# Rebalancing the mixer phase: the high/low split of the gated convolution output goes to GpSimd, and the Scalar engine's copies, squares and softmax steps are reordered

A Trainium2 kernel in raw Bass, reviewed for correctness before it was run.

## The reference

~~~python
import math
import jax, jax.numpy as jnp
from jax import lax
import numpy as np
D_MODEL = 1024
BATCH = 1
SEQ = 256
DEPTH = 1
CHUNK = 64
CONV_DIM = D_MODEL // 2
CONV_WIDTH = 3
ATTN_HEADS = 8
HEAD_DIM = 64
ATTN_DIM = ATTN_HEADS * HEAD_DIM
Q_BLOCK = 128
IN_SPLITS = (CONV_DIM, CONV_DIM, CONV_DIM, ATTN_DIM, ATTN_DIM, ATTN_DIM, ATTN_HEADS, D_MODEL, D_MODEL)
IN_COLS = sum(IN_SPLITS)
N_EXPERTS = 32
TOP_K = 4
D_FF = D_MODEL
SWIGLU_ALPHA = 1.702
SWIGLU_LIMIT = 7.0
ROUTE_BLOCK = 256
RMS_EPS = 1e-5
kernel_name = "hybrid_gated_conv_fox_moe_block"
def rmsnorm(x, g):
    xf = x.astype(jnp.float32)
    y = xf * lax.rsqrt(jnp.mean(xf * xf, axis=-1, keepdims=True) + RMS_EPS)
    return y.astype(x.dtype) * g
def split_cols(u):
    idx = np.cumsum(IN_SPLITS)[:-1].tolist()
    return jnp.split(u, idx, axis=-1)
def short_gated_conv(b_gate, c_gate, xc, conv_w):
    u = c_gate * xc
    S = u.shape[1]
    up = jnp.pad(u, ((0, 0), (CONV_WIDTH - 1, 0), (0, 0)))
    conv = sum(conv_w[j] * up[:, j:j + S] for j in range(CONV_WIDTH))
    return b_gate * conv
def forgetting_attention(q, k, v, logf):
    Bsz, S, H, Dh = q.shape
    nb = S // Q_BLOCK
    scale = 1.0 / math.sqrt(Dh)
    c = jnp.cumsum(logf, axis=1).transpose(0, 2, 1)
    kh = k.transpose(0, 2, 1, 3)
    vh = v.transpose(0, 2, 1, 3)
    qb = q.reshape(Bsz, nb, Q_BLOCK, H, Dh).transpose(1, 0, 3, 2, 4)
    cb = c.reshape(Bsz, H, nb, Q_BLOCK).transpose(2, 0, 1, 3)
    key_pos = jnp.arange(S)
    def block(args):
        qi, ci, i = args
        q_pos = i * Q_BLOCK + jnp.arange(Q_BLOCK)
        s = jnp.einsum('bhqd,bhkd->bhqk', qi, kh).astype(jnp.float32) * scale
        s = s + (ci[..., :, None] - c[:, :, None, :])
        s = jnp.where(key_pos[None, :] <= q_pos[:, None], s, -jnp.inf)
        p = jax.nn.softmax(s, axis=-1).astype(vh.dtype)
        return jnp.einsum('bhqk,bhkd->bhqd', p, vh)
    o = lax.map(block, (qb, cb, jnp.arange(nb)))
    return o.transpose(1, 0, 3, 2, 4).reshape(Bsz, S, H * Dh)
def moe_ffn(h, w_router, b_router, w_gate_up, b_gate_up, w_down, b_down):
    N, D = h.shape
    logits = (h @ w_router + b_router).astype(jnp.float32)
    top_val, top_idx = lax.top_k(logits, TOP_K)
    gates = jax.nn.softmax(top_val, axis=-1)
    M = N * TOP_K
    flat_e = top_idx.reshape(-1)
    flat_tok = (jnp.arange(M) // TOP_K).astype(jnp.int32)
    flat_w = gates.reshape(-1)
    order = jnp.argsort(flat_e, stable=True)
    sorted_e = flat_e[order]
    counts = jnp.bincount(flat_e, length=N_EXPERTS)
    padded = ((counts + ROUTE_BLOCK - 1) // ROUTE_BLOCK) * ROUTE_BLOCK
    start = jnp.cumsum(counts) - counts
    pend = jnp.cumsum(padded)
    pstart = pend - padded
    dest = pstart[sorted_e] + (jnp.arange(M) - start[sorted_e])
    n_blocks = -(-M // ROUTE_BLOCK) + N_EXPERTS
    P = n_blocks * ROUTE_BLOCK
    slot_tok = jnp.full((P,), N, jnp.int32).at[dest].set(flat_tok[order])
    slot_w = jnp.zeros((P,), h.dtype).at[dest].set(flat_w[order].astype(h.dtype))
    block_e = jnp.minimum(jnp.searchsorted(pend, jnp.arange(n_blocks) * ROUTE_BLOCK, side='right'), N_EXPERTS - 1)
    h_pad = jnp.concatenate([h, jnp.zeros((1, D), h.dtype)], axis=0)
    xs = h_pad[slot_tok].reshape(n_blocks, ROUTE_BLOCK, D)
    def expert_block(args):
        xb, e = args
        gu = xb @ w_gate_up[e] + b_gate_up[e]
        x_glu, x_lin = jnp.split(gu, 2, axis=-1)
        x_glu = jnp.minimum(x_glu, SWIGLU_LIMIT)
        x_lin = jnp.clip(x_lin, -SWIGLU_LIMIT, SWIGLU_LIMIT)
        act = (x_glu * jax.nn.sigmoid(SWIGLU_ALPHA * x_glu)) * (x_lin + 1.0)
        return act @ w_down[e] + b_down[e]
    ys = lax.map(expert_block, (xs, block_e)).reshape(P, D)
    out = jnp.zeros((N + 1, D), h.dtype).at[slot_tok].add(ys * slot_w[:, None])
    return out[:N]
def setup_inputs(seed: int = 0) -> dict:
    key = jax.random.key(seed)
    ks = jax.random.split(key, 16)
    f32 = jnp.float32
    nrm = lambda k, shp, s: jax.random.normal(k, shp, f32) * s
    return {
        "x": nrm(ks[0], (BATCH, SEQ, D_MODEL), 1.0),
        "g_mix": 1.0 + nrm(ks[1], (D_MODEL,), 0.02),
        "w_in": nrm(ks[2], (D_MODEL, IN_COLS), D_MODEL ** -0.5),
        "conv_w": nrm(ks[3], (CONV_WIDTH, CONV_DIM), CONV_WIDTH ** -0.5),
        "b_f": 3.0 + nrm(ks[4], (ATTN_HEADS,), 0.5),
        "w_conv_o": nrm(ks[5], (CONV_DIM, D_MODEL), CONV_DIM ** -0.5),
        "w_attn_o": nrm(ks[6], (ATTN_DIM, D_MODEL), ATTN_DIM ** -0.5),
        "w_out": nrm(ks[7], (D_MODEL, D_MODEL), D_MODEL ** -0.5),
        "g_ffn": 1.0 + nrm(ks[8], (D_MODEL,), 0.02),
        "w_router": nrm(ks[9], (D_MODEL, N_EXPERTS), D_MODEL ** -0.5),
        "b_router": nrm(ks[10], (N_EXPERTS,), 0.01),
        "w_gate_up": nrm(ks[11], (N_EXPERTS, D_MODEL, 2 * D_FF), D_MODEL ** -0.5),
        "b_gate_up": nrm(ks[12], (N_EXPERTS, 2 * D_FF), 0.01),
        "w_down": nrm(ks[13], (N_EXPERTS, D_FF, D_MODEL), D_FF ** -0.5),
        "b_down": nrm(ks[14], (N_EXPERTS, D_MODEL), 0.01),
        "g_final": 1.0 + nrm(ks[15], (D_MODEL,), 0.02),
    }
def reference(x, g_mix, w_in, conv_w, b_f, w_conv_o, w_attn_o, w_out, g_ffn, w_router, b_router, w_gate_up, b_gate_up, w_down, b_down, g_final):
    Bsz, S, D = x.shape
    for _ in range(DEPTH):
        h = rmsnorm(x, g_mix)
        u = h @ w_in
        cb, cc, cx, q, k, v, fl, gc, ga = split_cols(u)
        y_conv = short_gated_conv(cb, cc, cx, conv_w) @ w_conv_o
        logf = jax.nn.log_sigmoid((fl + b_f).astype(jnp.float32))
        hs = (Bsz, S, ATTN_HEADS, HEAD_DIM)
        o = forgetting_attention(q.reshape(hs), k.reshape(hs), v.reshape(hs), logf)
        y_attn = o @ w_attn_o
        mixed = jax.nn.sigmoid(gc) * y_conv + jax.nn.sigmoid(ga) * y_attn
        x = x + mixed @ w_out
        h2 = rmsnorm(x, g_ffn).reshape(Bsz * S, D)
        x = x + moe_ffn(h2, w_router, b_router, w_gate_up, b_gate_up, w_down, b_down).reshape(Bsz, S, D)
    return rmsnorm(x, g_final)
_drawn_inputs = setup_inputs
def setup_inputs(seed=0):
    import zlib
    import numpy as np
    out = dict(_drawn_inputs(seed))
    spreads = {}
    factors = {'b_gate_up': 8.0, 'b_down': 8.0, 'g_final': 2.861}
    for name, (base, spread) in spreads.items():
        noise = np.random.default_rng([zlib.crc32(name.encode()), seed]).standard_normal(out[name].shape)
        drawn = base * np.exp(spread * noise) if base else spread * noise
        out[name] = __import__('jax').numpy.asarray(drawn.astype(out[name].dtype))
    for name, factor in factors.items():
        out[name] = (out[name] * factor).astype(out[name].dtype)
    return out
~~~

## The kernel before

This version passed the check below.

Parts that the change does not touch are left out, as marked.

~~~python
from contextlib import ExitStack
import concourse.bass as bass
from concourse import mybir
P = 128
D = 1024
SEQ = 256
NT = SEQ // P
KD = D // P
CONV = 512
HEADS = 8
HD = 64
ATT = HEADS * HD
E = 32
TOPK = 4
FF = 1024
LIMIT = 7.0
ALPHA = 1.702
EPS = 1e-5
NSLOT = 16
SLOT = 2048
CAP = 64
USED = 64
XROUNDS = SEQ // USED - 1
TPB = 4
BODIES = E // TPB
XTASKS = -(-(SEQ * TOPK // (USED + 1)) // TPB) * TPB
XCOLS = XTASKS + 2
TCOLS = E + XCOLS
XBODIES = XTASKS // TPB
W_IN_GROUPS = 10
MIXER_USES = 2 * W_IN_GROUPS + 2 + 2 + 4
TASK_USES = 12
FREED = TASK_USES - 2
MASKED = -1e30
# ... lines 35 to 39 left out
ALU = mybir.AluOpType
ACT = mybir.ActivationFunctionType
AX = mybir.AxisListType
GROUPS = [("q", 0, 1536), ("k", 0, 2048), ("cc", 0, 512), ("cx", 0, 1024), ("v", 0, 2560), ("cb", 0, 0),
          ("gc", 0, 3080), ("gc", 1, 3592), ("ga", 0, 4104), ("ga", 1, 4616),
          ("yc", 0, 0), ("yc", 1, 512), ("ya", 0, 0), ("ya", 1, 512), ("x", 0, 0), ("x", 1, 512)]
FORGET_COL = 3072
TOKEN_MAJOR = ("v", "x")
BY_SCALAR = ("k", "v", "cc", "gc", "ga")
PROJ_USE = {"yc": 2 * W_IN_GROUPS, "ya": 2 * W_IN_GROUPS + 2, "x": 2 * W_IN_GROUPS + 4}
CHUNKS = [(g, k) for g, (kind, _, _) in enumerate(GROUPS) for k in range(4 if kind in ("yc", "ya") else KD)]
NCHUNK = len(CHUNKS)
NSPLIT = 3
HEAD_0, HEAD_STEP = 34, 2
CUMSUM_AT = 18
def group(kind, half=0):
    return [(k, h) for k, h, _ in GROUPS].index((kind, half))
def last_chunk(g):
    return max(c for c in range(NCHUNK) if CHUNKS[c][0] == g)
def use_of(c):
    g, k = CHUNKS[c]
    kind = GROUPS[g][0]
    return PROJ_USE[kind] + k // 2 if kind in PROJ_USE else 2 * g + k // 4
def chunks_done(u):
    return max(c for c in range(NCHUNK) if use_of(c) == u) + 1
def banks_read(g, b, by_scalar):
    return 2 * sum((k in BY_SCALAR) == by_scalar for k, _, _ in GROUPS[:g]) + b + 1
def build(nc, x, g_mix, w_in, conv_w, b_f, w_conv_o, w_attn_o, w_out, g_ffn, g_ffn_cols, w_router,
          b_router, w_gate_up, b_gate_up, w_down, b_down, g_final, out):
    with ExitStack() as ctx:
        def sb(name, shape, dt=F32):
            return ctx.enter_context(nc.sbuf_tensor(name, shape, dt))
        def sem(name):
            return ctx.enter_context(nc.semaphore(name))
        ps = [ctx.enter_context(nc.psum_tensor(f"ps{i}", [P, 512], F32)) for i in range(8)]
        KB = 1024
# ... lines 76 to 82 left out
        assert end - base == 201 * KB
        def at(name, where, off, shape, dt=F32):
            return nc.alloc_sbuf_tensor_at(name, shape, dt, offset=place[where] + off)
        ring = at("ring", "ring", 0, [P, NSLOT, SLOT])
        x_res = at("x_res", "x", 0, [P, NT, D])
# ... lines 88 to 92 left out
        hT = [at(f"hT{i}", "hT", 8 * KB * i, [P, KD, SEQ], F32R) for i in range(2)]
        mT = [at(f"mT{i}", "hT", 8 * KB * i, [P, KD, SEQ], F32R) for i in range(2)]
        qT = at("qT", "qk", 0, [P, 4, SEQ])
        kT = at("kT", "qk", 4 * KB, [P, 4, SEQ])
# ... lines 97 to 99 left out
        u_pad = at("u_pad", "u", 0, [P, 4, SEQ + 2])
        zT = [at("zT0", "cc", 0, [P, 4, SEQ], F32R), at("zT1", "u", 0, [P, 4, SEQ], F32R)]
        g_mix_b = at("g_mix_b", "gc", 0, [P, D])
        conv_s = at("conv_s", "gc", 0, [P, 4, SEQ])
        conv_t = at("conv_t", "gc", 4 * KB, [P, 4, SEQ])
        gate_c = at("gate_c", "gc", 0, [P, KD, SEQ])
        gate_a = at("gate_a", "ga", 0, [P, KD, SEQ])
        square0 = at("square0", "ga", 0, [P, 512])
# ... lines 108 to 110 left out
        p_sb = [[at(f"p_sb{i}{t}", "ga", 1536 * (i + 1) + 512 * t, [P, P * (t + 1)]) for t in range(NT)] for i in range(2)]
        pT_sb = [at(f"pT_sb{i}", "ga", 1536 * (i + 3), [P, 3 * P]) for i in range(2)]
        c_rest = at("c_rest", "ga", 0, [HEADS, SEQ])
        c_mid = at("c_mid", "ga", KB, [HEADS, SEQ], BF16)
# ... lines 115 to 201 left out
        h_ready = sem("h_ready")
        bank_read_v = sem("bank_read_v")
        conv_ready = sem("conv_ready")
        pv_done = sem("pv_done")
        gffn_loaded = sem("gffn_loaded")
        chunk_used = sem("chunk_used")
        wrt_loaded = sem("wrt_loaded")
        merged_ready = sem("merged_ready")
        bgu_loaded = sem("bgu_loaded")
        mlow_ready = sem("mlow_ready")
        bdown_loaded = sem("bdown_loaded")
        gfinal_loaded = sem("gfinal_loaded")
        gmix_loaded = sem("gmix_loaded")
        squares_summed = sem("squares_summed")
        sumsq_ready = sem("sumsq_ready")
        root_ready = sem("root_ready")
        high_ready = sem("high_ready")
        bank_read_s = sem("bank_read_s")
        h_turned = sem("h_turned")
        hT_high = sem("hT_high")
        fl_high_ready = sem("fl_high_ready")
        zlow_ready = sem("zlow_ready")
        zhigh_ready = sem("zhigh_ready")
        mhigh_ready = sem("mhigh_ready")
        forget_abs = sem("forget_abs")
        forget_exp = sem("forget_exp")
        forget_exp1 = sem("forget_exp1")
        forget_ln = sem("forget_ln")
        negmax_ready = sem("negmax_ready")
        probs_turned = sem("probs_turned")
        exp_ready = sem("exp_ready")
        probsT_ready = sem("probsT_ready")
        ohigh_ready = sem("ohigh_ready")
        x2_turned = sem("x2_turned")
        x2T_by_scalar = sem("x2T_by_scalar")
        rstd_ready = sem("rstd_ready")
        h2_scaled = sem("h2_scaled")
        h2_by_pool = sem("h2_by_pool")
        top_ready = sem("top_ready")
        gexp_ready = sem("gexp_ready")
        gathered = sem("gathered")
        xsT_ready = sem("xsT_ready")
        back_turned = sem("back_turned")
        back_ready = sem("back_ready")
# ... lines 246 to 288 left out
        w_in_k = w_in.rearrange("(k p) n -> p k n", p=P)
        proj = {"yc": w_conv_o.rearrange("(k p) n -> p k n", p=P), "ya": w_attn_o.rearrange("(k p) n -> p k n", p=P),
                "x": w_out.rearrange("(k p) n -> p k n", p=P)}
        gu_k = w_gate_up.rearrange("e (k p) n -> e p k n", p=P)
# ... lines 293 to 295 left out
        def mixer_source(u):
            c = [use_of(c) for c in range(NCHUNK)].index(u)
            g, k = CHUNKS[c]
            kind, _, col = GROUPS[g]
# ... lines 300 to 314 left out
        def _(sp):
# ... lines 316 to 328 left out
            def wait_for_slot(it, j, i):
                before = TASK_USES * j + i - NSLOT
                task, use = j + (before - TASK_USES * j) // TASK_USES, before % TASK_USES
                if isinstance(it, int) and TASK_USES * TPB * it + before < 0:
                    sp.wait_ge(low_ready, chunks_done(MIXER_USES + before))
                elif use in (7, TASK_USES - 1):
# ... lines 335 to 358 left out
            for t in range(NT):
                for half in range(2):
                    cols = slice(512 * half, 512 * half + 512)
                    sp.wait_ge(final_ready, 2 * t + half + 1)
                    sp.dma_start(out[0, P * t:P * t + P, cols], h_tok[:, t, cols]).then_inc(out_stored, 16)
            sp.wait_ge(out_stored, 16 * 2 * NT)
        @block.gpsimd
        def _(pool):
# ... lines 367 to 400 left out
            step(pool.memset(neg_c[:, :], 0.0))
            step(pool.tensor_copy(head_rows[:, :], ident[0:3 * 32, 0:HEADS]))
            for piece in (1, 2):
                step(pool.tensor_tensor(head_rows[:, :], head_rows[:, :], ident[0:3 * 32, 32 * piece:32 * piece + HEADS], ALU.add))
            pool.nop().then_inc(consts_made, 1)
            pool.wait_ge(cumsum_read, 3)
            step(pool.tensor_copy(c_mid[:, :], c_rest[:, :]))
            step(pool.tensor_tensor(c_rest[:, :], c_rest[:, :], c_mid[:, :], ALU.subtract))
            step(pool.tensor_copy(neg_c[32:32 + HEADS, :], c_mid[:, :]))
            pool.tensor_copy(neg_c[64:64 + HEADS, :], c_rest[:, :]).then_inc(neg_c_ready, 1)
            pool.wait_ge(neg_c_ready, 1)
            pool.wait_ge(small_loaded, 16 * 4)
            pool.wait_ge(h_ready, NT)
            for m in range(4):
                if m % 2 == 0:
                    pool.wait_ge(bank_read_v, banks_read(group("cx"), m // 2, False))
                step(pool.tensor_scalar(conv_s[:, m, :], u_pad[:, m, 0:SEQ], taps[:, 0, m:m + 1], None, ALU.mult))
                for j in (1, 2):
                    step(pool.tensor_scalar(conv_t[:, m, :], u_pad[:, m, j:j + SEQ], taps[:, j, m:m + 1], None, ALU.mult))
                    step(pool.tensor_tensor(conv_s[:, m, :], conv_s[:, m, :], conv_t[:, m, :], ALU.add))
                pool.nop().then_inc(conv_ready, 1)
            pool.wait_ge(pv_done, HEADS)
            pool.dma_start(g_ffn_b[:, :], g_ffn.rearrange("(a n) -> a n", a=1).broadcast_to([P, D]))\
                .then_inc(gffn_loaded, 16)
            pool.wait_ge(chunk_used, last_chunk(group("yc", 1)) + 1)
            pool.dma_start(w_rt[:, :, :], w_router.rearrange("(k p) n -> p k n", p=P)).then_inc(wrt_loaded, 16)
            pool.dma_start(g_ffn_col[:, :], g_ffn_cols).then_inc(wrt_loaded, 16)
            for half in range(2):
                for b in range(2):
                    m = 4 * half + 2 * b
                    pool.wait_ge(bank_read_v, banks_read(group("ya", half), b, False))
                    pool.tensor_tensor(gate_c[:, m:m + 2, :], gate_c[:, m:m + 2, :], gate_a[:, m:m + 2, :], ALU.add)\
                        .then_inc(merged_ready, 1)
            pool.wait_ge(merged_ready, 4)
            step(pool.memset(bias_gu[:, :], 0.0))
            pool.dma_start(bias_gu[0:E, :], b_gate_up).then_inc(bgu_loaded, 16)
            pool.wait_ge(wrt_loaded, 16 * 2)
            pool.tensor_tensor(w_rt[:, :, :], w_rt[:, :, :], g_ffn_col[:, :].rearrange("p (k a) -> p k a", a=1)
                               .broadcast_to([P, KD, E]), ALU.mult).then_inc(router_ready, 1)
            pool.wait_ge(mlow_ready, 4)
            pool.dma_start(bias_down[:, :], b_down).then_inc(bdown_loaded, 16)
            pool.dma_start(g_final_b[:, :], g_final.rearrange("(a n) -> a n", a=1).broadcast_to([P, D]))\
                .then_inc(gfinal_loaded, 16)
# ... lines 444 to 452 left out
        def _(act):
# ... lines 454 to 468 left out
            def high_part(c):
                if c == 0 or use_of(c) != use_of(c - 1):
                    u = use_of(c)
                    act.wait_ge(slot_loaded[u % NSLOT], 16 * (u // NSLOT + 1))
                if c >= NSPLIT:
                    act.wait_ge(chunk_used, c - NSPLIT + 1)
                act.copy(w_high[c % NSPLIT][:, :], chunk_in_ring(c)).then_inc(high_ready, 1)
            def read_bank(g, b):
                kind, half, _ = GROUPS[g]
                act.wait_ge(chunk_used, last_chunk(g) + 1)
                src = group_bank(g, b)[:, :]
                two = src.rearrange("p (m n) -> p m n", m=2)
                m = 4 * half + 2 * b
                if kind == "k":
                    ins = act.copy(kT[:, m:m + 2, :], two)
                elif kind == "v":
                    ins = act.copy(v_tok[:, b, :], src)
                elif kind == "cc":
                    ins = act.copy(cc[:, m:m + 2, :], two)
                elif kind == "gc":
                    ins = act.activation(gate_c[:, m:m + 2, :], two, ACT.Sigmoid)
                else:
                    ins = act.activation(gate_a[:, m:m + 2, :], two, ACT.Sigmoid)
# ... lines 492 to 498 left out
            for i in range(4):
                act.wait_ge(h_turned, i + 1)
                t, kk = i // 2, i % 2
                act.copy(hT[0][:, 4 * kk:4 * kk + 4, P * t:P * t + P],
                         ps[4 + i][:, :].rearrange("p (k n) -> p k n", k=4)).then_inc(hT_high, 1)
                if i == 2:
                    high_part(0)
            for c in range(1, NCHUNK + NSPLIT + 1):
                if c < NCHUNK:
                    high_part(c)
                if c == 5:
                    act.wait_ge(small_loaded, 16 * 4)
                    act.copy(fl_high[:, :, :], w_fl[:, :, :]).then_inc(fl_high_ready, 1)
                    load_table(ACT.Ln, 1)
                for g, (kind, half, _) in enumerate(GROUPS):
                    if c != last_chunk(g) + NSPLIT:
                        continue
                    if kind in BY_SCALAR:
                        if kind == "gc" and half == 0:
                            act.wait_ge(zlow_ready, 2)
                            load_table(ACT.Sigmoid, 2)
                        if kind == "gc" and half == 1:
                            act.wait_ge(conv_ready, 4)
                        if kind == "ga" and half == 0:
                            act.wait_ge(pv_done, HEADS)
                        for b in range(2):
                            read_bank(g, b)
                        if kind == "ga" and half == 1:
                            load_table(ACT.Sqrt, 3)
                    if kind == "cb":
                        for b in range(2):
                            act.wait_ge(bank_read_v, banks_read(g, b, False))
                            act.copy(zT[0][:, 2 * b:2 * b + 2, :], conv_s[:, 2 * b:2 * b + 2, :]).then_inc(zhigh_ready, 1)
                for g, (kind, half, _) in enumerate(GROUPS):
                    if c != min(last_chunk(g) + 1, NCHUNK) + NSPLIT:
                        continue
                    if kind == "ya":
                        for b in range(2):
                            m = 4 * half + 2 * b
                            act.wait_ge(merged_ready, 2 * half + b + 1)
                            act.copy(mT[0][:, m:m + 2, :], gate_c[:, m:m + 2, :]).then_inc(mhigh_ready, 1)
                    if kind == "x":
                        for t in range(NT):
                            act.wait_ge(bank_read_v, banks_read(g, t, False))
                            squares(1, t, half, square1)
                if c == last_chunk(group("x", 0)) + 4 + NSPLIT:
                    for t in range(NT):
                        act.wait_ge(x2_turned, t + 1)
                        act.copy(x2T[0][:, :, P * t:P * t + P], ps[4 + t][:, :].rearrange("p (k n) -> p k n", k=4))\
                           .then_inc(x2T_by_scalar, 1)
                if c == last_chunk(0) + NSPLIT:
                    act.wait_ge(forget_abs, 1)
                    act.activation(fa[:, :, :], fa[:, :, :], ACT.Exp, scale=-1.0).then_inc(forget_exp, 1)
                    act.wait_ge(forget_exp1, 1)
                    act.activation(fa[:, :, :], fa[:, :, :], ACT.Ln).then_inc(forget_ln, 1)
                h, off = divmod(c - HEAD_0 - NSPLIT, HEAD_STEP)
                if off == 0 and 0 <= h < HEADS:
                    for t in range(NT):
                        w = P * (t + 1)
                        act.wait_ge(negmax_ready, NT * h + t + 1)
                        if h >= 2:
                            act.wait_ge(probs_turned, h - 1)
                        act.activation(p_sb[h % 2][t][:, 0:w], s_sb[t][:, 0:w], ACT.Exp, bias=negmax[:, t:t + 1],
                                       accum_out=psum_row[:, t:t + 1]).then_inc(exp_ready, 1)
                h, off = divmod(c - HEAD_0 - NSPLIT - 4, HEAD_STEP)
                if off == 0 and 0 <= h < HEADS:
                    act.wait_ge(probs_turned, h + 1)
                    if h >= 2:
                        act.wait_ge(pv_done, h - 1)
                    act.copy(pT_sb[h % 2][:, :], ps[6][:, 0:3 * P]).then_inc(probsT_ready, 1)
                h, off = divmod(c - HEAD_0 - NSPLIT - 9, HEAD_STEP)
                if off == 0 and 0 <= h < HEADS and h % 2 == 1:
                    act.wait_ge(pv_done, h + 1)
                    act.copy(oT[0][:, h // 2, :], ps[7][:, 0:SEQ]).then_inc(ohigh_ready, 1)
            for t in range(NT):
                root(1, t)
            act.wait_ge(rstd_ready, 1)
            act.activation(h_tok[:, NT - 1, :], x_res[:, NT - 1, :], ACT.Copy, scale=rstd[:, 1, NT - 1:NT])\
               .then_inc(h2_scaled, 1)
            load_table(ACT.Exp, 4)
            for t in range(NT):
                act.wait_ge(top_ready, 1)
                act.activation(gexp[:, t, :], top8[:, t, 0:TOPK], ACT.Exp, bias=topn[:, t:t + 1],
                               accum_out=gsum[:, t:t + 1]).then_inc(gexp_ready, 1)
            load_table(ACT.Sigmoid, 5)
            def copy_gathered(pair, parity, half, bank=ps[6]):
                act.wait_ge(gathered, pair * 2 + half + 1)
                act.copy(xsT[parity][:, 4 * half:4 * half + 4, :],
                         bank[:, :].rearrange("p (k n) -> p k n", k=4)).then_inc(xsT_ready, 1)
            def copy_back(pair, parity):
                act.wait_ge(back_turned, pair + 1)
                act.copy(back[parity][:, :], ps[6][:, 0:SEQ]).then_inc(back_ready, 1)
            def task(n, pair, parity, b):
                act.wait_ge(glu_clamped, n + 1)
                act.activation(sig[:, :], glu[:, :], ACT.Sigmoid, scale=ALPHA).then_inc(sigmoid_ready, 1)
                copy_gathered(pair + 1, 1 - parity, b)
                act.wait_ge(act_turned, n + 1)
                act.copy(act_T[:, :], ps[7][:, :]).then_inc(actT_ready, 1)
                act.wait_ge(down_ready, n + 1)
                act.copy(ys[0][64 * b:64 * b + 64, :], ps[7][0:64, :]).then_inc(ys_ready, 1)
                act.copy(ys[1][64 * b:64 * b + 64, :], ps[7][64:128, :]).then_inc(ys_ready, 1)
                if b == 0:
                    copy_back(pair + 1, 1 - parity)
# ... lines 602 to 622 left out
        def _(dve):
# ... lines 624 to 634 left out
            def low_part(c):
                dve.wait_ge(high_ready, c + 1)
                dve.tensor_tensor(w_low[c % NSPLIT][:, :], chunk_in_ring(c), w_high[c % NSPLIT][:, :].bitcast(F32),
                                  ALU.subtract).then_inc(low_ready, 1)
            def read_bank(g, b):
                kind, half, _ = GROUPS[g]
                dve.wait_ge(chunk_used, last_chunk(g) + 1)
                src = group_bank(g, b)[:, :]
                two = src.rearrange("p (m n) -> p m n", m=2)
                m = 4 * half + 2 * b
                if kind == "q":
                    ins = dve.tensor_scalar(qT[:, m:m + 2, :], two, HD ** -0.5, None, ALU.mult)
                elif kind == "cx":
                    dve.wait_ge(bank_read_s, banks_read(group("cc"), b, True))
                    ins = dve.tensor_tensor(u_pad[:, m:m + 2, 2:2 + SEQ], two, cc[:, m:m + 2, :], ALU.mult)
                elif kind == "cb":
                    dve.wait_ge(conv_ready, m + 2)
                    ins = dve.tensor_tensor(conv_s[:, m:m + 2, :], two, conv_s[:, m:m + 2, :], ALU.mult)
                elif kind == "yc":
                    dve.wait_ge(bank_read_s, banks_read(group("gc", half), b, True))
                    ins = dve.tensor_tensor(gate_c[:, m:m + 2, :], two, gate_c[:, m:m + 2, :], ALU.mult)
                elif kind == "ya":
                    dve.wait_ge(bank_read_s, banks_read(group("ga", half), b, True))
                    ins = dve.tensor_tensor(gate_a[:, m:m + 2, :], two, gate_a[:, m:m + 2, :], ALU.mult)
                else:
                    xs = x_res[:, b, 512 * half:512 * half + 512]
                    ins = dve.tensor_tensor(xs, src, xs, ALU.add)
                ins.then_inc(bank_read_v, 1)
            def z_low(b):
                m = 2 * b
                dve.wait_ge(zhigh_ready, b + 1)
                dve.tensor_tensor(zT[1][:, m:m + 2, :], conv_s[:, m:m + 2, :], zT[0][:, m:m + 2, :].bitcast(F32),
                                  ALU.subtract).then_inc(zlow_ready, 1)
            def merged_low(half, b):
                m = 4 * half + 2 * b
                dve.wait_ge(mhigh_ready, 2 * half + b + 1)
                dve.tensor_tensor(mT[1][:, m:m + 2, :], gate_c[:, m:m + 2, :], mT[0][:, m:m + 2, :].bitcast(F32),
                                  ALU.subtract).then_inc(mlow_ready, 1)
            for t in range(NT):
                root_of(0, t)
                dve.wait_ge(gmix_loaded, 16)
                dve.scalar_tensor_tensor(out=h_tok[:, t, :], in0=x_res[:, t, :], scalar=rstd[:, 0, t:t + 1],
                                         in1=g_mix_b[:, :], op0=ALU.mult, op1=ALU.mult).then_inc(h_ready, 1)
            for i in range(4):
                if i == 3:
                    low_part(0)
                dve.wait_ge(hT_high, i + 1)
                t, kk = i // 2, i % 2
                k4 = slice(4 * kk, 4 * kk + 4)
                dve.tensor_tensor(hT[1][:, k4, P * t:P * t + P], ps[4 + i][:, :].rearrange("p (k n) -> p k n", k=4),
                                  hT[0][:, k4, P * t:P * t + P].bitcast(F32), ALU.subtract).then_inc(hT_low, 1)
            for c in range(1, NCHUNK + NSPLIT + 1):
                if c < NCHUNK:
                    low_part(c)
                if c == 5:
                    dve.wait_ge(fl_high_ready, 1)
                    dve.tensor_tensor(fl_low[:, :, :], w_fl[:, :, :], fl_high[:, :, :].bitcast(F32), ALU.subtract)\
                       .then_inc(fl_low_ready, 1)
                for g, (kind, half, _) in enumerate(GROUPS):
                    if c == last_chunk(g) + NSPLIT and kind not in BY_SCALAR:
                        for b in range(2):
                            read_bank(g, b)
                    for b in range(2):
                        if kind == "cb" and c == last_chunk(g) + NSPLIT + 1:
                            z_low(b)
                        if kind == "ya" and c == last_chunk(g) + NSPLIT + 1 + b:
                            merged_low(half, b)
                if c == last_chunk(0) + NSPLIT:
                    dve.wait_ge(forget_ready, 1)
                    step(dve.tensor_tensor(fz[:, :, :], ps[7][:, 0:NT * HEADS].rearrange("p (t h) -> p t h", t=NT),
                                           bf_b[:, :].rearrange("p (a h) -> p a h", a=1)
                                           .broadcast_to([P, NT, HEADS]), ALU.add))
                    step(dve.tensor_scalar(fa[:, :, :], fz[:, :, :], -1.0, None, ALU.mult))
                    dve.tensor_tensor(fa[:, :, :], fa[:, :, :], fz[:, :, :], ALU.max).then_inc(forget_abs, 1)
                    dve.wait_ge(forget_exp, 1)
                    dve.tensor_scalar(fa[:, :, :], fa[:, :, :], 1.0, None, ALU.add).then_inc(forget_exp1, 1)
                    dve.wait_ge(forget_ln, 1)
                    dve.scalar_tensor_tensor(out=logf[:, :, :], in0=fz[:, :, :], scalar=0.0, in1=fa[:, :, :],
                                             op0=ALU.min, op1=ALU.subtract).then_inc(logf_ready, 1)
                if c == CUMSUM_AT + NSPLIT:
                    dve.wait_ge(cumsum_ready, 1)
                    dve.tensor_copy(c_q[:, :, :], ps[7][:, 16:32].rearrange("p (t h) -> p t h", t=NT)).then_inc(cumsum_read, 1)
                    dve.wait_ge(consts_made, 3)
                    dve.tensor_scalar(neg_c[0:HEADS, :], ps[7][0:HEADS, 64:64 + SEQ], -1.0, None, ALU.mult).then_inc(cumsum_read, 1)
                    dve.wait_ge(cumsum_read, 2)
                    dve.scalar_tensor_tensor(out=c_rest[:, :], in0=ps[7][0:HEADS, 64:64 + SEQ], scalar=-1.0,
                                             in1=neg_c[0:HEADS, :], op0=ALU.mult, op1=ALU.subtract).then_inc(cumsum_read, 1)
                h, off = divmod(c - HEAD_0 - NSPLIT, HEAD_STEP)
                if off == 0 and 0 <= h < HEADS:
                    for t in range(NT):
                        u, w = NT * h + t, P * (t + 1)
# ... lines 726 to 730 left out
                        dve.tensor_reduce(negmax[:, t:t + 1], s_sb[t][:, 0:w], AX.X, ALU.max, negate=True)\
                           .then_inc(negmax_ready, 1)
                h, off = divmod(c - HEAD_0 - NSPLIT - 1, HEAD_STEP)
                if off == 0 and 0 <= h < HEADS:
                    for t in range(NT):
                        u, w = NT * h + t, P * (t + 1)
# ... lines 737 to 739 left out
                        dve.tensor_scalar(probs, probs, prec[:, t:t + 1], None, ALU.mult)\
                           .then_inc(probs_ready, 1)
                h, off = divmod(c - HEAD_0 - NSPLIT - 9, HEAD_STEP)
                if off == 0 and 0 <= h < HEADS and h % 2 == 1:
                    dve.wait_ge(ohigh_ready, h // 2 + 1)
                    dve.tensor_tensor(oT[1][:, h // 2, :], ps[7][:, 0:SEQ], oT[0][:, h // 2, :].bitcast(F32),
                                      ALU.subtract).then_inc(olow_ready, 1)
            for t in range(NT):
                dve.wait_ge(x2_turned, NT + t + 1)
# ... lines 749 to 817 left out
            def task(n_task):
                dve.wait_ge(gu_ready, n_task + 1)
                dve.tensor_scalar(glu[:, :], ps[4][:, :], LIMIT, None, ALU.min).then_inc(glu_clamped, 1)
                dve.tensor_scalar(lin[:, :], ps[5][:, :], LIMIT, -LIMIT, ALU.min, ALU.max).then_inc(gu_read, 1)
                dve.wait_ge(sigmoid_ready, n_task + 1)
                dve.tensor_tensor(swi[:, :], glu[:, :], sig[:, :], ALU.mult).then_inc(swi_ready, 1)
# ... lines 824 to 850 left out
            step(dve.tensor_tensor(tasks[0:E, E:TCOLS], xge[:, :], xlt[:, :], ALU.mult))
            step(dve.tensor_scalar(xst[:, :], iota_f[0:E, 0:XCOLS], xbase[:, :], 1.0, ALU.subtract, ALU.add))
            dve.scalar_tensor_tensor(out=xst[:, :], in0=xst[:, :], scalar=float(USED), in1=tasks[0:E, E:TCOLS],
                                     op0=ALU.mult, op1=ALU.mult).then_inc(xtasks_ready, 1)
# ... lines 855 to 863 left out
            for t in range(NT):
                step(dve.tensor_copy(table[:, t, :, E:TCOLS], tab[:, t, :, :]))
                step(dve.tensor_tensor(table[:, t, 0, E:TCOLS], table[:, t, 0, E:TCOLS], tstart[:, :], ALU.subtract))
            dve.engine_nop().then_inc(table_ready, 1)
            with dve.Fori(BODIES // 2, BODIES) as it:
# ... lines 869 to 875 left out
            for t in range(NT):
                root_of(2, t)
                for half in range(2):
                    cols = slice(512 * half, 512 * half + 512)
                    dve.scalar_tensor_tensor(out=h_tok[:, t, cols], in0=ps[2 * t + half][:, :], scalar=rstd[:, 2, t:t + 1],
                                             in1=g_final_b[:, cols], op0=ALU.mult, op1=ALU.mult).then_inc(final_ready, 1)
        @block.tensor
        def _(pe):
# ... lines 884 to 890 left out
            def products(c):
                g, k = CHUNKS[c]
                kind = GROUPS[g][0]
                if k == 0 and g >= 2:
                    by_scalar = GROUPS[g - 2][0] in BY_SCALAR
                    pe.wait_ge(bank_read_s if by_scalar else bank_read_v, banks_read(g - 2, 1, by_scalar))
                pe.wait_ge(low_ready, c + 1)
                wh, wl = w_high[c % NSPLIT], w_low[c % NSPLIT]
                a = {"yc": zT, "ya": oT, "x": mT}.get(kind, hT)
                if kind in TOKEN_MAJOR:
                    for t in range(NT):
                        high, low = (part[:, k, P * t:P * t + P] for part in a)
                        for i, (act_part, w_part) in enumerate(((high, wh), (high, wl), (low, wh))):
                            ins = pe.matmul(group_bank(g, t)[:, :], act_part, w_part[:, :], start=(k == 0 and i == 0),
                                            stop=False, skip_group_check=True)
                else:
                    for m in range(4):
                        bank = group_bank(g, m // 2)[:, SEQ * (m % 2):SEQ * (m % 2) + SEQ]
                        cols = slice(P * m, P * m + P)
                        for i, (w_part, act_part) in enumerate(((wh, a[0]), (wh, a[1]), (wl, a[0]))):
                            ins = pe.matmul(bank, w_part[:, cols], act_part[:, k, :],
                                            start=(k == 0 and i == 0 and m % 2 == 0), stop=False, skip_group_check=True)
                ins.then_inc(chunk_used, 1)
            def scores(h):
                m, lo = h // 2, HD * (h % 2)
                for t in range(NT):
# ... lines 917 to 919 left out
                    pe.matmul(ps[4 + t][:, 0:w], qT[lo:lo + HD, m, P * t:P * t + P], kT[lo:lo + HD, m, 0:w],
                              start=True, stop=False)
                    pe.matmul(ps[4 + t][:, 0:w], head_rows[:, h:h + 1].broadcast_to([3 * 32, P]), neg_c[:, 0:w],
                              start=False, stop=True).then_inc(scores_ready, 1)
            def turn_probs(h):
                pe.wait_ge(probs_ready, NT * h + NT)
                if h >= 1:
                    pe.wait_ge(probsT_ready, h)
                pe.transpose(ps[6][:, 0:P], p_sb[h % 2][0][:, 0:P], ident[:, :])
                pe.transpose(ps[6][:, P:2 * P], p_sb[h % 2][1][:, 0:P], ident[:, :])
                pe.transpose(ps[6][:, 2 * P:3 * P], p_sb[h % 2][1][:, P:2 * P], ident[:, :]).then_inc(probs_turned, 1)
            def values(h):
                pe.wait_ge(probsT_ready, h + 1)
                if h % 2 == 0 and h >= 2:
                    pe.wait_ge(olow_ready, h // 2)
                lo = HD * (h % 2)
                pe.matmul(ps[7][lo:lo + HD, 0:SEQ], v_tok[:, 0, HD * h:HD * h + HD], pT_sb[h % 2][:, 0:SEQ],
                          start=True, stop=False, skip_group_check=True)
                pe.matmul(ps[7][lo:lo + HD, P:SEQ], v_tok[:, 1, HD * h:HD * h + HD], pT_sb[h % 2][:, SEQ:3 * P],
                          start=False, stop=True, skip_group_check=True).then_inc(pv_done, 1)
            def turn_x2(t, half):
                pe.wait_ge(bank_read_v, banks_read(group("x", half), t, False))
                for k in range(4):
                    c = P * (4 * half + k)
# ... lines 944 to 957 left out
            for c in range(NCHUNK):
# ... lines 959 to 962 left out
                if kind == "yc" and half == 0 and k % 2 == 0:
                    pe.wait_ge(zlow_ready, k // 2 + 1)
                if kind == "ya" and half == 0:
                    pe.wait_ge(olow_ready, k + 1)
# ... lines 967 to 997 left out
                if off == 0 and 0 <= h < HEADS:
                    if h == 0:
                        pe.wait_ge(cumsum_read, 3)
                        pe.wait_ge(neg_c_ready, 1)
                        pe.wait_ge(bank_read_v, banks_read(group("q"), 1, False))
                        pe.wait_ge(bank_read_s, banks_read(group("k"), 1, True))
                    scores(h)
                h, off = divmod(c - HEAD_0 - 4, HEAD_STEP)
# ... lines 1006 to 1008 left out
                if off == 0 and 0 <= h < HEADS:
                    if h == 0:
                        pe.wait_ge(bank_read_s, banks_read(group("v"), 1, True))
                    values(h)
            for t in range(NT):
# ... lines 1014 to 1022 left out
            pe.matmul(ps[6][:, E:2 * E], ones[:, :], chosen[:, 0, :], start=True, stop=False)
            pe.matmul(ps[6][:, E:2 * E], below[:, :], chosen[:, 1, :], start=False, stop=True).then_inc(rank_ready, 1)
            def gather(pair, half, bank=ps[6]):
                pe.wait_ge(pick_ready, pair + 1)
# ... lines 1027 to 1142 left out
_INS = ["x", "g_mix", "w_in", "conv_w", "b_f", "w_conv_o", "w_attn_o", "w_out", "g_ffn", "g_ffn_cols", "w_router",
        "b_router", "w_gate_up", "b_gate_up", "w_down", "b_down", "g_final"]
def kernel(**inputs):
# ... lines 1146 to 1150 left out
    for name in _INS:
# ... lines 1152 to 1158 left out
        args.append(nc.dram_tensor(f"in_{name}", a.shape, mybir.dt.from_np(a.dtype), kind="ExternalInput").ap())
    args.append(nc.dram_tensor("out_0", (1, SEQ, D), F32, kind="ExternalOutput").ap())
# ... lines 1161 to 1164 left out
~~~

## The change

The split of the gated convolution output into a float32r high part and its residual moves from the Scalar and Vector engines to GpSimd, which already computes the convolution and is then idle. This removes the `zhigh_ready` handshake between the Scalar and Vector engines. On the Scalar engine, the two merged-gate copies of each half are spread over two chunk trips to match `merged_low`, the last squares run one trip earlier, and the transposed-probability copy goes ahead of the exponentials in the same trip. The aim is to shorten the Scalar and Vector queues that feed the weight split for the PE.

~~~diff
--- before.py
+++ after.py
@@ -220,9 +220,8 @@
         h_turned = sem("h_turned")
         hT_high = sem("hT_high")
         fl_high_ready = sem("fl_high_ready")
         zlow_ready = sem("zlow_ready")
-        zhigh_ready = sem("zhigh_ready")
         mhigh_ready = sem("mhigh_ready")
         forget_abs = sem("forget_abs")
         forget_exp = sem("forget_exp")
         forget_exp1 = sem("forget_exp1")
@@ -418,8 +417,14 @@
                 for j in (1, 2):
                     step(pool.tensor_scalar(conv_t[:, m, :], u_pad[:, m, j:j + SEQ], taps[:, j, m:m + 1], None, ALU.mult))
                     step(pool.tensor_tensor(conv_s[:, m, :], conv_s[:, m, :], conv_t[:, m, :], ALU.add))
                 pool.nop().then_inc(conv_ready, 1)
+            for b in range(2):
+                m = slice(2 * b, 2 * b + 2)
+                pool.wait_ge(bank_read_v, banks_read(group("cb"), b, False))
+                step(pool.tensor_copy(zT[0][:, m, :], conv_s[:, m, :]))
+                pool.tensor_tensor(zT[1][:, m, :], conv_s[:, m, :], zT[0][:, m, :].bitcast(F32), ALU.subtract)\
+                    .then_inc(zlow_ready, 1)
             pool.wait_ge(pv_done, HEADS)
             pool.dma_start(g_ffn_b[:, :], g_ffn.rearrange("(a n) -> a n", a=1).broadcast_to([P, D]))\
                 .then_inc(gffn_loaded, 16)
             pool.wait_ge(chunk_used, last_chunk(group("yc", 1)) + 1)
@@ -524,21 +529,16 @@
                         for b in range(2):
                             read_bank(g, b)
                         if kind == "ga" and half == 1:
                             load_table(ACT.Sqrt, 3)
-                    if kind == "cb":
-                        for b in range(2):
-                            act.wait_ge(bank_read_v, banks_read(g, b, False))
-                            act.copy(zT[0][:, 2 * b:2 * b + 2, :], conv_s[:, 2 * b:2 * b + 2, :]).then_inc(zhigh_ready, 1)
                 for g, (kind, half, _) in enumerate(GROUPS):
-                    if c != min(last_chunk(g) + 1, NCHUNK) + NSPLIT:
-                        continue
-                    if kind == "ya":
-                        for b in range(2):
-                            m = 4 * half + 2 * b
-                            act.wait_ge(merged_ready, 2 * half + b + 1)
-                            act.copy(mT[0][:, m:m + 2, :], gate_c[:, m:m + 2, :]).then_inc(mhigh_ready, 1)
-                    if kind == "x":
+                    late = c - last_chunk(g) - NSPLIT
+                    if kind == "ya" and late in (1, 2):
+                        b = late - 1
+                        m = 4 * half + 2 * b
+                        act.wait_ge(merged_ready, 2 * half + b + 1)
+                        act.copy(mT[0][:, m:m + 2, :], gate_c[:, m:m + 2, :]).then_inc(mhigh_ready, 1)
+                    if kind == "x" and late == 1 - half:
                         for t in range(NT):
                             act.wait_ge(bank_read_v, banks_read(g, t, False))
                             squares(1, t, half, square1)
                 if c == last_chunk(group("x", 0)) + 4 + NSPLIT:
@@ -550,8 +550,14 @@
                     act.wait_ge(forget_abs, 1)
                     act.activation(fa[:, :, :], fa[:, :, :], ACT.Exp, scale=-1.0).then_inc(forget_exp, 1)
                     act.wait_ge(forget_exp1, 1)
                     act.activation(fa[:, :, :], fa[:, :, :], ACT.Ln).then_inc(forget_ln, 1)
+                h, off = divmod(c - HEAD_0 - NSPLIT - 4, HEAD_STEP)
+                if off == 0 and 0 <= h < HEADS:
+                    act.wait_ge(probs_turned, h + 1)
+                    if h >= 2:
+                        act.wait_ge(pv_done, h - 1)
+                    act.copy(pT_sb[h % 2][:, :], ps[6][:, 0:3 * P]).then_inc(probsT_ready, 1)
                 h, off = divmod(c - HEAD_0 - NSPLIT, HEAD_STEP)
                 if off == 0 and 0 <= h < HEADS:
                     for t in range(NT):
                         w = P * (t + 1)
@@ -559,14 +565,8 @@
                         if h >= 2:
                             act.wait_ge(probs_turned, h - 1)
                         act.activation(p_sb[h % 2][t][:, 0:w], s_sb[t][:, 0:w], ACT.Exp, bias=negmax[:, t:t + 1],
                                        accum_out=psum_row[:, t:t + 1]).then_inc(exp_ready, 1)
-                h, off = divmod(c - HEAD_0 - NSPLIT - 4, HEAD_STEP)
-                if off == 0 and 0 <= h < HEADS:
-                    act.wait_ge(probs_turned, h + 1)
-                    if h >= 2:
-                        act.wait_ge(pv_done, h - 1)
-                    act.copy(pT_sb[h % 2][:, :], ps[6][:, 0:3 * P]).then_inc(probsT_ready, 1)
                 h, off = divmod(c - HEAD_0 - NSPLIT - 9, HEAD_STEP)
                 if off == 0 and 0 <= h < HEADS and h % 2 == 1:
                     act.wait_ge(pv_done, h + 1)
                     act.copy(oT[0][:, h // 2, :], ps[7][:, 0:SEQ]).then_inc(ohigh_ready, 1)
@@ -659,13 +659,8 @@
                 else:
                     xs = x_res[:, b, 512 * half:512 * half + 512]
                     ins = dve.tensor_tensor(xs, src, xs, ALU.add)
                 ins.then_inc(bank_read_v, 1)
-            def z_low(b):
-                m = 2 * b
-                dve.wait_ge(zhigh_ready, b + 1)
-                dve.tensor_tensor(zT[1][:, m:m + 2, :], conv_s[:, m:m + 2, :], zT[0][:, m:m + 2, :].bitcast(F32),
-                                  ALU.subtract).then_inc(zlow_ready, 1)
             def merged_low(half, b):
                 m = 4 * half + 2 * b
                 dve.wait_ge(mhigh_ready, 2 * half + b + 1)
                 dve.tensor_tensor(mT[1][:, m:m + 2, :], gate_c[:, m:m + 2, :], mT[0][:, m:m + 2, :].bitcast(F32),
@@ -694,10 +689,8 @@
                     if c == last_chunk(g) + NSPLIT and kind not in BY_SCALAR:
                         for b in range(2):
                             read_bank(g, b)
                     for b in range(2):
-                        if kind == "cb" and c == last_chunk(g) + NSPLIT + 1:
-                            z_low(b)
                         if kind == "ya" and c == last_chunk(g) + NSPLIT + 1 + b:
                             merged_low(half, b)
                 if c == last_chunk(0) + NSPLIT:
                     dve.wait_ge(forget_ready, 1)
~~~

## The check

The check is the build for the chip, then a run in the instruction-level simulator with its race detector on. The run must end, and the outputs must be finite and agree with the reference within bounds. The ways it can end:

A. it passes
B. a data race: two accesses to the same memory (SBUF, PSUM or DRAM) that nothing orders, a PSUM bank conflict among them
C. a semaphore race: a wait that different increments can meet, or an increment or clear that is not ordered with a wait and can change what the wait sees
D. deadlock or hang: instructions wait on each other for ever, whether the build finds the cycle, the simulator stops, or the run times out
E. NaN or inf turns up in an output or on the way
F. wrong values: finite, but they differ from the reference by more than the check allows
G. a read of memory that was never written or still holds another tile's data, or an access out of bounds
H. the build refuses the kernel: no space, an operand or instruction that the hardware rules do not allow, or a check of the builder such as low-precision accumulation
I. the chip stops the program with an error

## The review, before the run

Chunk numbers used: cx 24–31, v 32–39, cb 40–47, gc0 48–55, gc1 56–63, yc0 80–83, ya0 88–91, ya1 92–95, x0 96–103, x1 104–111. NCHUNK is 112 and the engine loops run to c=115.

**zT on GpSimd, inputs.** `conv_s[0:2]` and `conv_s[2:4]` are last written by DVE's cb read at c=50. Pool waits `banks_read(group("cb"), b, False)`. The non-scalar groups before cb are q and cx, so the values are 5 and 6, and DVE increments in that order. DVE itself waits `conv_ready` 2 and 4, both raised before Pool's new loop, so there is no cycle.

**Aliases.**
- `zT0` lies on `cc`. Its only visible reader, DVE's cx read, is covered by Pool's earlier waits on `bank_read_v` for cx.
- `zT1` lies on `u_pad`. Its conv reads are Pool's own, and each is closed by `step`.
- ACT work before c=50 is covered as well: DVE's c=50 trip first waits `high_ready` 51.

**Copy to subtract.** The copy sits inside `step(...)`, so the subtract reads a finished `zT[0]`. The subtract carries `zlow_ready`, so PE's waits for 1 and 2 cover both parts. Both increments come from one in-order engine, as with `merged_ready`.

**conv_s reused as gate_c.** ACT writes gate_c 0–3 only after `act.wait_ge(zlow_ready, 2)`, which follows both Pool reads of `conv_s`. gate_c 4–7, over `conv_t`, keeps the `conv_ready` 4 wait. The removed ACT wait on cb ordered nothing else that is visible.

**zT region afterwards.** The next Pool DMAs wait on `pv_done` and then on yc1's `chunk_used`. Reuse of the zT space therefore follows PE's reads.

**mT copies.** `late in (1, 2)` gives c=95, 96 for ya0 and c=99, 100 for ya1. These are exactly DVE's `merged_low` trips, and `mhigh_ready` rises 1, 2, 3, 4 in the order DVE waits. ACT's high_part(100) needs only chunk 97, while mT m=6,7 is first needed by chunk 102. No circular wait appears.

**Squares.** x0 stays at c=107. x1 moves from c=115 to c=114, the trip of DVE's read, and ACT still waits `bank_read_v`. DVE has no wait on later ACT work there. Both trips lie inside the loop, so the number of calls is unchanged.

**pT copy before Exp.** At c=41+2h, ACT now does pT(h) before exp(h+2).
- pT(h) needs turn_probs(h), at PE c=38+2h. That needs exp(h) through DVE and pT(h−1); both are earlier ACT trips.
- It also needs `pv_done` h−1, that is values(h−2). The even ones from values(2) on need an `olow_ready`, for example values(2) needs olow 1, fed by ACT's c=48 copy; pT(4) comes at c=49.
- scores(h+2), queued ahead of turn_probs(h), needs DVE to drain scores(h+1), which should rest on exp(h) at most.
- Nothing needs exp(h+2), so there is no deadlock. Exp's own waits are unchanged, so `p_sb`, `negmax` and `psum_row` stay protected.

**PSUM.** Pool touches only SBUF here. `ps[6]` and `ps[7]` keep their handshakes, and no bank gains a reader.

**Names and shapes.** `m` becomes a slice inside Pool's loop and is reassigned before its next integer use. Both sides are [P, 2, 256]. The visible uses of `zhigh_ready` are all removed.

**Least trusted place.** `pool.tensor_copy(zT[0][:, m, :], conv_s[:, m, :])` makes GpSimd produce a float32r value. No visible line shows Pool writing that dtype, although Pool already casts to BF16 for `c_mid`. If Pool did not round, the residual would become zero and y_conv would lose the split's extra bits. That is a small error unless a top-k choice flips. A builder refusal is the other way this could fail. The hidden `step` is the second unknown, but later Pool code already uses it the same way.

Chances: A 84%, B 4%, C 2%, D 3%, E 1%, F 3%, G 1%, H 2%, I 0%.

Forecast: A

## The result

The version passed the check.

## Which parts matter

Each of these was run through the same check:

- the change without its part at lines 554 to 554 (from `h, off = divmod(c - HEAD_0 - NSPLIT, HEAD_STEP)`) of the kernel before: deadlocked ("DeadlockException: Deadlock detected! / simulate(): machine quiescent with 58 timeline(s) still parked — deadlock: /   core 0 I-1241: parked on SemWait { wait: SyncWait { sync_type: semaphore, id: 128, ant_name: Some("bank_read_v"), wait_mode: sem_ge_imm, wait_value: Some(5), wait_reg: None }, receive_overhead_ns: 35 }")
- the change without its part at lines 563 to 568 (from `h, off = divmod(c - HEAD_0 - NSPLIT - 4, HEAD_STEP)`) of the kernel before: failed with a data race ("PsumBankConflict: PSUM bank conflict (core 0): Activation READ(ps6) and the earlier PE WRITE(ps6) both use PSUM bank 6, partitions 0-31, and nothing orders them: the earlier instruction is PE instruction #536 and engine Activation is only synchronized with PE instructions through #511. Two engines may not access one 2048-byte PSUM bank within the same 32-partition quadrant at the same time, reads included and whether or not their bytes overlap (here partitions 0-127 on PE and 0-127 on Activation): the bank is one single-ported RAM per partition and the h")

## Why

Two runs with a part left out decide the pT move. The other places rest on the code and the pass.

**One pT copy per head.** The change inserts the copy into `pT_sb` ahead of the Exp block and deletes the old one behind it. Each left-out run undoes one half, so ACT makes no copy or two.

- *Insertion left out, deletion kept: no copy.* Nothing visible then raises `probsT_ready`.
  - On PE, `pe.wait_ge(probsT_ready, h + 1)` in `values` stands before the head's PV products. `turn_probs` also waits for `h` from head 1 on. Without that semaphore PE cannot pass them, and later weight chunks stay unused.
  - On DVE, `dve.wait_ge(chunk_used, last_chunk(g) + 1)` for cb stands before its fifth `bank_read_v` increment.
  - On Pool, the new wait `banks_read(group("cb"), b, False)` is 2·2+0+1 = 5 for b=0 and stands before the zT copy.
  - So Pool waits for DVE, DVE for PE, and PE for a copy that no longer exists. The message names `bank_read_v` at 5, the end of this chain. The root is a missing producer, not a cycle. PE's exact stopping point is in omitted lines.
- *Deletion left out, insertion kept: two copies.* ACT reads `ps[6]` twice per head. The first copy raises `probsT_ready`, which releases PE's next `turn_probs` to write `ps[6]`. The second copy's only wait on that bank, `probs_turned` at `h + 1`, is already met. Nothing orders its read against that write, and the run reports ACT READ(ps6) against PE WRITE(ps6). The surplus increments also let later PE waits pass early.

In the full change each head has one copy and one increment. The kernel before, with the copy after Exp, passed too. The runs therefore do not show that the new position is needed.

**zT on GpSimd.** Pool waits 5, then 6, on `bank_read_v`, so DVE's cb products are in `conv_s`. `step(pool.tensor_copy(zT[0][:, m, :], ...))` precedes the subtract, and only the subtract carries `zlow_ready`. PE's waits for 1 and 2 thus cover both parts. Putting the increment on the copy would let PE read an unfinished `zT[1]` (not run).

**conv_s under gate_c.** Both start at offset 0 of "gc". `act.wait_ge(zlow_ready, 2)` before the first gc read now means that both Pool subtracts have finished with `conv_s`. Waiting for 1 would let the Sigmoid overwrite rows 2–3 before the second split (not run).

**Order inside Pool.** The split loop stands after the convolution loop, which raises `conv_ready` to 4. DVE's cb reads wait for 2 and 4. Had the split stood first, Pool would wait for 5 ahead of its own `conv_ready` increments, while DVE waits for `conv_ready` ahead of the fifth `bank_read_v`: a cycle (not run).

**Retimed ACT work.** `late in (1, 2)` puts the mT copies at c=95, 96, 99 and 100, the trips of DVE's `merged_low`. The last squares move from c=115 to c=114, DVE's read trip, and keep their `bank_read_v` wait.

**Not settled.** No run isolates the GpSimd split or the retimed copies. The pass shows that the build accepts Pool writing F32R and that the outputs are within bounds. It does not show how exactly Pool rounds to F32R, nor whether the change is faster.

## On a chip

The pass leaves open whether GpSimd on the chip rounds a float32r output as the Scalar engine does, which the residual in `zT[1]` depends on; nothing shown settles that. The Trainium skill's "GPSIMD Engine Reference" says consecutive Pool instructions do not synchronise the Q7 cores, but each core owns 16 partitions and the copy and subtract use the same partitions, so that cross-core hazard does not arise here. That is no reason to drop `step`: the passage is about reads of another core's partitions.

## The review in hindsight

The forecast was right. For the new Pool code the deciding step was following `zlow_ready` to its visible waiters: "The subtract carries `zlow_ready`, so PE's waits for 1 and 2 cover both parts", together with `act.wait_ge(zlow_ready, 2)` guarding `conv_s` against `gate_c`. For the softmax order it was tracing pT(h) back to earlier trips and finding that "Nothing needs exp(h+2), so there is no deadlock."

One real gap remains. Under "pT copy before Exp" the review checked whom the copy waits for, but never said that the diff deletes the old copy, so that `probsT_ready` still rises once per head. Both left-out runs fail on that count. With no copy, PE is starved and the run stops with a wait on `bank_read_v` at 5. With two, ACT reads `ps[6]` against PE's next transposes. Counting `.then_inc(probsT_ready, 1)` in the changed text would have closed the point in one line.

Naming the F32R write by GpSimd as least trusted was reasonable, since no visible earlier line had Pool writing that dtype. The build accepted it and the values stayed within bounds.

## What to carry to other kernels

When a block that carries a semaphore increment is moved within one engine's program, count the increments per trip after the edit: here zero copies deadlocked and two gave a PSUM bank conflict. A wait that has already been met does not protect a second read of the same bank once the first read's increment has released the next writer. In a deadlock report, follow the parked semaphore back through its producers, since the named wait may lie several engines away from the missing increment.
